# A change to a kernel

A Trainium2 kernel in raw Bass. Each change is traced through the code before it is run; then its result is given, and at the end why.

## The inputs

From the reference program:

~~~python
D_MODEL = 2048
BATCH = 1
SEQ = 256
DEPTH = 1
CHUNK = 64
QUERY_BLOCK = 128
SB_HEADS = 8
SB_HEAD_DIM = 128
MLA_HEADS = 8
MLA_NOPE_DIM = 128
MLA_ROPE_DIM = 64
MLA_V_DIM = 128
MLA_Q_RANK = 768
MLA_KV_RANK = 512
N_BRANCHES = 2
D_FF = -(-8 * D_MODEL // (3 * 256)) * 256
ROPE_THETA = 10000.0
NORM_EPS = 1e-6
NEG_INF = -1e30
SB_WIDTH = SB_HEADS * SB_HEAD_DIM
MLA_QK_DIM = MLA_NOPE_DIM + MLA_ROPE_DIM
IN_WIDTHS = [SB_WIDTH, SB_WIDTH, SB_WIDTH, MLA_Q_RANK, MLA_KV_RANK, MLA_ROPE_DIM, N_BRANCHES * D_MODEL]
D_IN = int(sum(IN_WIDTHS))
IN_OFFSETS = [int(o) for o in np.cumsum(IN_WIDTHS)[:-1]]
DEPTH_2 = 2
GRID_W = 64
N_MIXERS = 2
BLOCK_Q = 128
CHUNK_2 = 128
RMS_EPS = 1e-6
LN_EPS = 1e-5
A_HEADS = 16
A_KV_HEADS = 4
A_HEAD_DIM = D_MODEL // A_HEADS
A_GROUP = A_HEADS // A_KV_HEADS
A_WIDTH = A_HEADS * A_HEAD_DIM
A_KV_WIDTH = A_KV_HEADS * A_HEAD_DIM
A_IN = 2 * A_WIDTH + 2 * A_KV_WIDTH
R_HEADS = 8
R_QK_DIM = D_MODEL // R_HEADS
R_V_DIM = 2 * R_QK_DIM
def setup_inputs(seed=0):
    out = dict(first_inputs(seed))
    for name, value in second_inputs(seed + 1).items():
        if name != "x":
            out[name + "_2"] = value
    return out
def setup_inputs(seed=0):
    import zlib
    import numpy as np
    out = dict(_drawn_inputs(seed))
    spreads = {}
    factors = {'q_norm': 2.935, 'attn_q_gain_2': 8.0, 'attn_k_gain_2': 8.0}
    for name, (base, spread) in spreads.items():
        noise = np.random.default_rng([zlib.crc32(name.encode()), seed]).standard_normal(out[name].shape)
        drawn = base * np.exp(spread * noise) if base else spread * noise
        out[name] = __import__('jax').numpy.asarray(drawn.astype(out[name].dtype))
    for name, factor in factors.items():
        out[name] = (out[name] * factor).astype(out[name].dtype)
    return out
~~~

## The kernel

This version passes the check below. Parts that the changes do not touch are left out, as marked.

~~~python
from contextlib import ExitStack
import numpy as np
import concourse.bass as bass
from concourse import mybir
F32, F32R, I32 = mybir.dt.float32, mybir.dt.float32r, mybir.dt.int32
ALU = mybir.AluOpType
ACT = mybir.ActivationFunctionType
AX = mybir.AxisListType
ds = bass.ds
P = 128
T = 2
TOK = T * P
D = 2048
DK = D // P
SB_H, HD = 8, 128
MLA_H, ROPE, QK_DIM = 8, 64, 192
# ... lines 17 to 26 left out
R = 4
UE = 1024
CW = 512
UNITS = {}
# ... lines 31 to 34 left out
    UNITS[_name] = _n
    _n += _u
N_UNITS = _n
# ... lines 38 to 40 left out
def at_least(eng, sem, value):
    if not (isinstance(value, int) and value <= 0):
        eng.wait_ge(sem, value)
def repeat(eng, n, body, own=None, last=False):
    if own:
        own.enter()
    body(0)
    if own:
        own.measured()
    end = n - 1 if last else n
    if end > 1:
        with eng.Fori(1, end) as i:
            if own:
                own.at(i)
            body(i)
    if last:
        if own:
            own.at(n - 1)
        body(n - 1)
    if own:
        own.leave(n)
class Own:
    def __init__(self, eng, sem):
        self.eng, self.sem = eng, sem
        self.base, self.k, self.i, self.per = 0, 0, 0, 0
    def mark(self, instruction):
        instruction.then_inc(self.sem, 1)
        self.k += 1
# ... lines 69 to 86 left out
def slot_of(base, i, per):
    return base % R, base // R + i * (per // R), base + i * per
def build(nc, x, xT, positions, g_pre, w_in, b_gate, g_lat, w_uq, w_ukv, w_o_sb, w_o_mla, w_out, g_post_mix,
# ... lines 90 to 93 left out
    with ExitStack() as ctx:
# ... lines 95 to 97 left out
        def place(name, shape, dt, offset):
            n = 4
            for s in shape[1:]:
                n *= s
            assert offset + n <= lo_end + size, (name, offset + n - lo_end, size)
            return nc.alloc_sbuf_tensor_at(name, shape, dt, offset=offset)
        def put(name, shape, dt):
            t = place(name, shape, dt, top[0])
            n = 4
            for s in shape[1:]:
                n *= s
            top[0] += -(-n // 32) * 32
            return t
        raw = put("raw", [P, R, UE], F32)
        whi = put("whi", [P, R, UE], F32R)
        wlo = put("wlo", [P, R, UE], F32R)
# ... lines 114 to 117 left out
        ident = put("ident", [P, P], F32)
# ... lines 119 to 124 left out
        gffn_c = put("gffn_c", [P, DK], F32)
        glat_c = put("glat_c", [P, 10], F32)
        cos_m = put("cos_m", [P, T, ROPE], F32)
        sin_m = put("sin_m", [P, T, ROPE], F32)
        r1 = put("r1", [P, 2], F32)
        rlat = put("rlat", [P, 4], F32)
        r2 = put("r2", [P, 2], F32)
        ssum = put("ssum", [P, 16], F32)
# ... lines 133 to 139 stand in the diff
        rs_h = put("rs_h", [P, 16], F32)
        nmax = put("nmax", [P, 4, 2], F32)
        psum_ = put("psum_", [P, 4, 2], F32)
        prec = put("prec", [P, 4, 2], F32)
        stats = put("stats", [P, 2, 4, 6], F32)
        mv = put("mv", [P, 2, 2], F32)
        lg = put("lg", [P, 16], F32)
        h0 = -(-top[0] // 512) * 512
        h = place("h", [P, T, D], F32, h0)
        K = 1024
# ... lines 150 to 164 left out
        W = h0 + 86 * K
# ... lines 166 to 188 left out
        osh1 = place("osh1", [P, 4, TOK], F32R, h0 + 40 * K)
        osl1 = place("osl1", [P, 4, TOK], F32R, h0 + 44 * K)
        gbc1 = place("gbc1", [P, D], F32, W)
        tmp1 = place("tmp1", [P, D], F32, W + 8 * K)
        actT = place("actT", [P, 44, TOK], F32, h0 + 16 * K)
        osh2 = place("osh2", [P, 4, TOK], F32R, h0 + 60 * K)
        osl2 = place("osl2", [P, 4, TOK], F32R, h0 + 64 * K)
        gbc2 = place("gbc2", [P, D], F32, h0 + 68 * K)
        tmp2 = place("tmp2", [P, D], F32, h0 + 76 * K)
# ... lines 198 to 200 left out
        osh3 = place("osh3", [P, 4, TOK], F32R, h0 + 56 * K)
        osl3 = place("osl3", [P, 4, TOK], F32R, h0 + 60 * K)
# ... lines 203 to 225 left out
        rgT = place("rgT", [P, 32, TOK], F32, h0 + 76 * K)
        rt = place("rt", [P, CW], F32, h0 + 108 * K)
# ... lines 228 to 233 stand in the diff
        whole = [acc[:].rearrange("p a b c -> p (a b c)"), aux[:].rearrange("p a c -> p (a c)")]
        names = {}
        def sem(name):
            if name not in names:
                names[name] = ctx.enter_context(nc.semaphore(name))
            return names[name]
        landed = [sem(f"weights_landed{s}") for s in range(R)]
        hi_done, lo_done, used = sem("hi_done"), sem("lo_done"), sem("unit_used")
        consts, act_own, dve_own = sem("consts"), sem("act_own"), sem("dve_own")
        block = ctx.enter_context(nc.Block())
        @block.sync
        def _(sp):
            def load(base, i, per, src, width):
                slot, turn, n = slot_of(base, i, per)
# ... lines 248 to 252 left out
                sp.dma_start(dst, src).then_inc(landed[slot], 16)
# ... lines 254 to 257 left out
            def rows(name, n_kt, w):
                def body(i):
                    for k in range(2):
                        for half in range(2):
                            load(UNITS[name] + 2 * k + half, i, 4,
                                 w[ds(i * 2 * P + k * P, P), half * UE:(half + 1) * UE], UE)
                repeat(sp, n_kt // 2, body)
# ... lines 265 to 281 left out
            def up(i):
# ... lines 283 to 288 left out
            rows("aout", DK, a_w_out)
            def ret(i):
                cols = [i * CW, i * CW + 2048, i * 1024 + 4096, i * 1024 + 4608, i * 1024 + 8192, i * 1024 + 8704]
                for c, col in enumerate(cols):
                    chunk(UNITS["ret"] + 8 * c, i, 48, r_w_in, 8, col)
            repeat(sp, 4, ret)
# ... lines 295 to 301 stand in the diff
        def _(pool):
            def bring(name, pairs):
# ... lines 304 to 306 left out
            bring("consts", [(ident[:], c_ident), (gffn_c[:], g_ffn), (glat_c[:], g_lat),
                             (pos_i[:], positions), (invf[:], c_invf.partition_broadcast(P))])
            bring("masks", [(mask_raw[:, 0:P], c_ntri), (mask_raw[:, P:2 * P], c_nones),
                            (mask_raw[:, 2 * P:5 * P], c_mask_sb), (mask_raw[:, 5 * P:9 * P], c_mask_mla)])
# ... lines 311 to 331 stand in the diff
                              (dist[:, 0], c_dist_f.rearrange("(t p) n -> p t n", p=P)),
                              (dist[:, 1], c_dist_b.rearrange("(t p) n -> p t n", p=P)),
# ... lines 334 to 346 stand in the diff
                pe.matmul(dst, lh, rh, start=start, stop=False, skip_group_check=True)
                pe.matmul(dst, lh, rl, start=False, stop=False, skip_group_check=True)
                return pe.matmul(dst, ll, rh, start=False, stop=stop, skip_group_check=True)
            def unit(base, i, per, pair, kt0, restart=None, sh=xh, sl=xl, width=CW):
                slot, turn, n = slot_of(base, i, per)
                pe.wait_ge(lo_done, n + 1)
                for k in range(2):
                    for t in range(T):
                        tok = slice(t * P, (t + 1) * P)
# ... lines 356 to 358 left out
                last.then_inc(used, 1)
            def turn_blocks(src, blocks, bank0=0):
                for b in range(blocks):
                    for t in range(T):
# ... lines 363 to 392 stand in the diff
                        pe.wait_ge(sem(name + "_stage"), i * 4 + k + 3)
                        for half in range(2):
                            slot, turn, n = slot_of(UNITS[name] + 4 + 2 * k + half, i, 8)
                            pe.wait_ge(lo_done, n + 1)
                            for c in range(2):
                                for t in range(T):
                                    tok = slice(t * P, (t + 1) * P)
                                    cols = slice(c * CW, (c + 1) * CW)
                                    buf = (k + 2) % 4
# ... lines 402 to 410 stand in the diff
                at_least(pe, sem(name + "_cpA"), c)
                at_least(pe, sem(name + "_cpD"), c)
# ... lines 413 to 493 left out
            for c in range(4):
# ... lines 495 to 500 left out
                for u in range(2):
                    slot, turn, n = slot_of(UNITS["ukv"] + 2 * c + u, 0, 4)
                    pe.wait_ge(lo_done, n + 1)
                    for k in range(2):
                        for t in range(T):
                            tok = slice(t * P, (t + 1) * P)
# ... lines 507 to 563 left out
            def mla_logits(n, hh):
# ... lines 565 to 568 left out
                for t in range(T):
                    tok, keys = slice(t * P, (t + 1) * P), slice(0, (t + 1) * P)
                    cols = slice(t * TOK, t * TOK + (t + 1) * P)
# ... lines 572 to 614 left out
            def mix(i):
                for u in range(8):
                    if u % 4 == 0:
# ... lines 618 to 620 left out
                        at_least(pe, sem(f"mix_free{u // 4}"), i)
                    unit(UNITS["mix"] + u, i, 8, u // 4, 2 * u, MLA_H, yTh, yTl)
                    if u == 3 and not (isinstance(i, int) and i == 0):
                        mix_turn(i - 1)
            repeat(pe, 4, mix)
            def mix_turned():
# ... lines 627 to 655 stand in the diff
            def up_turn(j):
                pe.wait_ge(sem("up_dve"), j + 1)
                at_least(pe, sem("up_cpA"), j)
# ... lines 659 to 661 left out
            def up(i):
                first = isinstance(i, int) and i == 0
                at_least(pe, sem("up_act"), i)
                for u in range(4 if first else 0, 16):
                    if first and u in (4, 6):
                        pe.wait_ge(sem("ffn_xlo"), u // 2 + 5)
                    if u == 8:
                        at_least(pe, sem("up_dve"), i)
                    unit(UNITS["up"] + u, i, 16, u // 8, 2 * (u % 8))
                    if u == 3 and not (isinstance(i, int) and i == 0):
                        up_turn(i - 1)
            repeat(pe, 11, up)
            def up_turned():
# ... lines 675 to 681 stand in the diff
                at_least(pe, sem("a_cpA"), c)
                at_least(pe, sem("a_cpD"), c)
# ... lines 684 to 703 left out
            def ag_logits(n, e, kv):
                pe.wait_ge(sem("ag_q"), n + 1)
                at_least(pe, sem("ag_exp"), n - 1)
                for t in range(T):
                    tok = slice(t * P, (t + 1) * P)
# ... lines 709 to 719 left out
            def ag_values(n, kv):
                pe.wait_ge(sem("ag_pl"), n + 1)
                at_least(pe, sem("ag_o"), n)
                for t in range(T):
                    tok = slice(t * P, (t + 1) * P)
# ... lines 725 to 762 left out
            def ag_free(half):
# ... lines 764 to 769 left out
            def ag_turned():
                pe.wait_ge(sem("ag_exp"), 16)
# ... lines 772 to 778 stand in the diff
                at_least(pe, sem("r_qlo"), 2 * n)
                turn_blocks(s1, 4).then_inc(sem("r_ctr"), 1)
# ... lines 781 to 789 left out
            def r_out(i, hh):
                pe.wait_ge(sem("r_pl"), i * 2 + hh + 1)
                pe.wait_ge(sem("r_evD"), i * 6 + hh + 3)
                for t in range(T):
                    tok = slice(t * P, (t + 1) * P)
# ... lines 795 to 801 left out
            def ret(i):
# ... lines 803 to 829 left out
            def r_free(half):
                pe.wait_ge(sem("r_evA"), 23 + half)
                pe.wait_ge(sem("r_evD"), 23 + half)
# ... lines 833 to 840 left out
        def _(act):
            own = Own(act, act_own)
            A = nc.scalar.activation
            def split(base, i, per):
                slot, turn, n = slot_of(base + R, i, per)
# ... lines 846 to 853 stand in the diff
                    act.wait_ge(used, i * 8 + UNITS[name] + 2 * kt0 - 6)
                else:
                    act.wait_ge(used, UNITS[name] - 8)
                A(sh[:, kt0 % 4], src[:, kt] if isinstance(kt, int) else src[:, ds(kt, 1)].squeeze(1),
                      ACT.Copy).then_inc(sem(name + "_sthi"), 1)
            def rows(name, n_kt, src, sh, turned):
                base = UNITS[name]
                turned()
                for u in range(4):
                    split(base + u, 0, 4)
                for kt in (4, 5):
                    stage(name, src, sh, kt)
                def body(i, more=True):
                    for k in range(4):
                        for half in range(2):
                            split(base + 4 + 2 * k + half, i, 8)
                        if more or k < 2:
                            stage(name, src, sh, 6 + k, i)
                repeat(act, (n_kt - 4) // 4 - 1, body)
                body((n_kt - 4) // 4 - 1, more=False)
# ... lines 874 to 883 left out
            def x_hi(k):
                if k in pieces:
                    act.wait_ge(sem(f"x_in{pieces.index(k)}"), 16)
                A(xh[:, k], xT_raw[:, k], ACT.Copy, scale=gpre_c[:, k:k + 1]).then_inc(sem("x_hi"), 1)
# ... lines 888 to 903 left out
                act.wait_ge(sem(name + "_tr"), c + 1)
# ... lines 905 to 944 left out
            def lat_hi(blocks):
                for b in blocks:
                    act.wait_ge(sem("lat_tr"), b // 2 + 1)
                    A(latTh[:, b], aux[:, b // 2 % 4, (b % 2) * TOK:(b % 2 + 1) * TOK], ACT.Copy,
                      scale=glat_c[:, b:b + 1]).then_inc(sem("lat_hi"), 1)
# ... lines 950 to 1047 left out
            def mla_stage(n, hh, i):
                at_least(act, sem("mla_v"), n - 1)
                A(mqh[:, hh, 0], at(qnT, n), ACT.Copy)
                half = slice(hh * ROPE, (hh + 1) * ROPE)
# ... lines 1052 to 1109 left out
            def mix_turned():
# ... lines 1111 to 1114 left out
            def bank_ready(name, end, b):
                if b < 7:
                    act.wait_ge(sem("bank_done"), BANKED[name] + b + 1)
                else:
                    act.wait_ge(used, end)
            def squares(name, end, b):
                bank_ready(name, end, b)
                if b >= 4:
                    act.wait_ge(sem("ss_banks"), BANKED[name] // 7 * 8 + b - 3)
                A((s0, s1)[b % 4 // 2][:, b % 2], banks[b], ACT.Square,
                  accum_out=ssum[:, b:b + 1]).then_inc(sem("ss_banks"), 1)
            def hi_of_tile(name, t, b, gain=None):
                act.wait_ge(sem(name + "_tr"), 4 * t + b + 1)
                src, dst = banks[4 * t + b], xh[:, 4 * b:4 * b + 4, t * P:(t + 1) * P]
                if gain is None:
                    last = A(dst, src.rearrange("p (k n) -> p k n", k=4), ACT.Copy)
                else:
# ... lines 1132 to 1152 stand in the diff
                    act.wait_ge(sem("ss_ffn") if t else sem("ss_banks"), 2 if t else 8)
                    for half in range(2):
                        A((s0, s1)[half][:].rearrange("p a b -> p (a b)"), h[:, t, half * 1024:(half + 1) * 1024], ACT.Square,
                          accum_out=ssum[:, 8 + 2 * t + half:9 + 2 * t + half]).then_inc(sem("ss_ffn"), 1)
# ... lines 1157 to 1159 left out
            def up(i):
                for u in range(16):
# ... lines 1162 to 1169 left out
                    if u == 7:
                        if isinstance(i, int) and i == 0:
                            act.wait_ge(sem("dve_stage"), DVE_STAGE["r2"])
                        act.wait_ge(used, i * 16 + UNITS["up"] + 8)
                        for t in range(T):
                            last = A(s0[:, t], acc[:, 0, t], ACT.Silu, scale=r2[:, t:t + 1])
                        last.then_inc(sem("up_act"), 1)
            repeat(act, 11, up, last=True)
            def up_turned():
                up_cp(10)
# ... lines 1180 to 1186 stand in the diff
                A(s0[:, 0], acc[:, pair, 0], ACT.Copy).then_inc(sem("a_evA"), 1)
            def a_sq(c):
# ... lines 1189 to 1203 left out
            for c in range(4, 6):
# ... lines 1205 to 1210 left out
                else:
                    act.wait_ge(used, UNITS["aqkv"] + 48)
# ... lines 1213 to 1216 left out
            def ag_exp(n, e):
                act.wait_ge(sem("ag_max"), n + 1)
                at_least(act, sem("ag_ptr"), n - 1)
                for t in range(T):
                    last = A(ap_[:, e % 2, t], aux[:, e % 2, t * TOK:(t + 1) * TOK], ACT.Exp,
                             bias=nmax[:, e, t:t + 1], accum_out=psum_[:, e, t:t + 1])
# ... lines 1223 to 1230 left out
            def ag_silu(g, pair):
                act.wait_ge(used, g * 8 + UNITS["ag"] + 8)
# ... lines 1233 to 1267 left out
            repeat(act, 2, ag, last=True)
            ag_silu(3, 1)
            def ag_turned():
                ag_cp(3, aux[:, 0])
# ... lines 1272 to 1278 stand in the diff
                A(lg[:], lg[:], ACT.Ln, scale=-1.0, bias=1.0).then_inc(sem("act_stage"), 1)
            def r_ev(i, c):
                act.wait_ge(used, i * 48 + 8 * (c + 1) + UNITS["ret"])
                if c == 0:
                    A(s0[:, 0], acc[:, 0, 0], ACT.Copy).then_inc(sem("r_evA"), 1)
                elif c == 1:
                    at_least(act, sem("r_rot"), i * 2 + 1)
                    A(s0[:, 0], acc[:, 1, 0], ACT.Copy, scale=R_QK ** -0.5).then_inc(sem("r_evA"), 1)
# ... lines 1287 to 1307 left out
            def ret(i):
# ... lines 1309 to 1332 left out
            repeat(act, 4, ret, last=True)
            def r_turned():
                r_gcp(7)
# ... lines 1336 to 1345 stand in the diff
            V = nc.vector
            def f32(x_):
                return x_.bitcast(F32)
# ... lines 1349 to 1352 left out
            def split(base, i, per):
                slot, turn, n = slot_of(base + R, i, per)
# ... lines 1355 to 1362 stand in the diff
                if kt0 >= 4:
                    dve.wait_ge(used, i * 8 + UNITS[name] + 2 * kt0 - 6)
                else:
                    dve.wait_ge(used, UNITS[name] - 8)
                V.tensor_tensor(sl[:, kt0 % 4], at(src, kt), f32(sh[:, kt0 % 4]), ALU.subtract).then_inc(sem(name + "_stage"), 1)
            def rows(name, n_kt, src, sh, sl, turned):
                base = UNITS[name]
                turned()
                for u in range(4):
                    split(base + u, 0, 4)
                for kt in (4, 5):
                    stage(name, src, sh, sl, kt)
                def body(i, more=True):
                    for k in range(4):
                        for half in range(2):
                            split(base + 4 + 2 * k + half, i, 8)
                        if more or k < 2:
                            stage(name, src, sh, sl, 6 + k, i)
                repeat(dve, (n_kt - 4) // 4 - 1, body)
                body((n_kt - 4) // 4 - 1, more=False)
# ... lines 1383 to 1390 left out
            def rsqrt_one(c, meanwhile):
                v, y, t_, ti, vh = (x_[:, c:c + 1] for x_ in (rs_v, rs_y, rs_t, rs_i, rs_h))
                own.mark(V.tensor_scalar(ti, v.bitcast(I32), 1, None, ALU.logical_shift_right))
                own.step(V.tensor_scalar(vh, v, -0.5, None, ALU.mult))
                seeded = V.tensor_scalar(y.bitcast(I32), ti, -1.0, RSQRT_SEED, ALU.mult, ALU.add)
                for n in range(3):
                    own.mark(seeded if n == 0 else V.scalar_tensor_tensor(y, t_, 1.5, y, ALU.add, ALU.mult))
                    ready = own.now()
                    meanwhile(n)
                    dve.wait_ge(dve_own, ready)
                    own.step(V.scalar_tensor_tensor(t_, y, vh, y, ALU.mult, ALU.mult))
                own.mark(V.scalar_tensor_tensor(y, t_, 1.5, y, ALU.add, ALU.mult))
                meanwhile(3)
                own.wait()
# ... lines 1405 to 1423 left out
                dve.wait_ge(sem(name + "_tr"), c + 1)
# ... lines 1425 to 1593 left out
            def mla_stage(n, hh, i):
                dve.wait_ge(sem("mla_sthi"), n + 1)
                V.tensor_tensor(mql[:, hh, 0], at(qnT, n), f32(mqh[:, hh, 0]), ALU.subtract)
                half = slice(hh * ROPE, (hh + 1) * ROPE)
# ... lines 1598 to 1641 left out
            def mix(i):
# ... lines 1643 to 1656 left out
                dve.wait_ge(used, i * 8 + UNITS["mix"] + 8)
# ... lines 1658 to 1661 left out
                V.tensor_tensor(s0[:], s0[:], s1[:], ALU.add).then_inc(sem("mix_dve"), 1)
            repeat(dve, 4, mix, last=True)
            def mix_turned():
# ... lines 1665 to 1668 left out
            def bank_ready(name, end, b):
                if b < 7:
                    dve.wait_ge(sem("bank_done"), BANKED[name] + b + 1)
                else:
                    dve.wait_ge(used, end)
            def lo_of_tile(name, t, b, gain=None):
                dve.wait_ge(sem(name + "_xhi"), 4 * t + b + 1)
                src, tok = banks[4 * t + b], slice(t * P, (t + 1) * P)
                if gain is None:
                    last = V.tensor_tensor(xl[:, 4 * b:4 * b + 4, tok], src.rearrange("p (k n) -> p k n", k=4),
                                           f32(xh[:, 4 * b:4 * b + 4, tok]), ALU.subtract)
                else:
                    for k in range(4):
                        kt = 4 * b + k
# ... lines 1683 to 1701 stand in the diff
                    for b in range(4):
# ... lines 1703 to 1712 stand in the diff
                own.step(V.tensor_scalar(rs_v[:, 0:2], ssum[:, 0:2], 1.0 / D, EPS, ALU.mult, ALU.add))
                rsqrt(2)
                own.step(V.tensor_copy(r2[:], rs_y[:, 0:2]))
                V.tensor_copy(mark[:], rs_y[:, 0:1]).then_inc(sem("dve_stage"), 1)
# ... lines 1717 to 1719 left out
            def up(i):
# ... lines 1721 to 1729 left out
                dve.wait_ge(used, i * 16 + UNITS["up"] + 16)
                dve.wait_ge(sem("up_act"), i + 1)
                for t in range(T):
                    last = V.scalar_tensor_tensor(s0[:, t], acc[:, 1, t], r2[:, t:t + 1], s0[:, t], ALU.mult, ALU.mult)
                last.then_inc(sem("up_dve"), 1)
            repeat(dve, 11, up, last=True)
            def up_turned():
                up_cp(10)
                dve.wait_ge(sem("up_cpA"), 11)
# ... lines 1739 to 1745 stand in the diff
                own.mark(V.tensor_tensor(cgs[:, 2 * w], ctab[:, 0], gain.broadcast_to([P, T, HD]), ALU.mult))
                for q in range(4):
                    other = q ^ 1
                    own.mark(V.tensor_tensor(cgs[:, 2 * w + 1, :, 32 * q:32 * q + 32], ctab[:, 1, :, 32 * q:32 * q + 32],
                                             gain[:, :, 32 * other:32 * other + 32].broadcast_to([P, T, 32]), ALU.mult))
            own.wait()
            def a_ev(c, pair, done):
                dve.wait_ge(used, done)
# ... lines 1754 to 1836 left out
            def ag(i):
                for c in range(2):
# ... lines 1839 to 1844 left out
                    V.tensor_tensor(kvl[:, c, 1].rearrange("p (t d) -> p t d", t=T), av[:, :, ds(g * HD, HD)],
                                    f32(kvh[:, c, 1]).rearrange("p (t d) -> p t d", t=T),
                                    ALU.subtract).then_inc(sem("ag_kv"), 1)
# ... lines 1848 to 1868 left out
            def ag_turned():
# ... lines 1870 to 1872 left out
                V.tensor_copy(mark[:], rs_y[:, 0:1]).then_inc(sem("dve_stage"), 1)
# ... lines 1874 to 1876 left out
            def add_layer_norm(product, end, tab, done, name=None):
                def cols(x_, b):
                    return x_[:, b * CW:(b + 1) * CW]
                def added(t, b):
                    bank_ready(product, end, 4 * t + b)
                    own.mark(V.scalar_tensor_tensor(cols(h[:, t], b), cols(h[:, t], b), float(ALPHA), banks[4 * t + b],
                                                    ALU.mult, ALU.add))
# ... lines 1884 to 1904 stand in the diff
                        V.scalar_tensor_tensor(cols(h[:, t], b), cols(h[:, t], b), rs_y[:, t:t + 1], cols(tab[:, 1], b),
                                               ALU.mult, ALU.add).then_inc(sem(done), 1)
                if name:
                    for b in range(4):
                        lo_of_tile(name, 1, b)
            dve.wait_ge(sem("gains_in"), 64)
            add_layer_norm("aout", UNITS["ret"], lng1, "attn_done", "r")
            def r_ev(i, c):
                dve.wait_ge(used, i * 48 + 8 * (c + 1) + UNITS["ret"])
# ... lines 1914 to 1918 left out
                elif c < 4:
                    dve.wait_ge(sem("r_evA"), i * 6 + c + 1)
                    V.tensor_tensor(rvl[:, c - 2], acc[:, c % 2], f32(rvh[:, c - 2]), ALU.subtract).then_inc(sem("r_evD"), 1)
# ... lines 1922 to 1932 left out
            def r_decay_arg(n, hh):
                head = n
                own.step(V.tensor_scalar(dmat[:, hh], dist[:, 0], at2(lg, head), None, ALU.mult))
                V.scalar_tensor_tensor(dmat[:, hh], dist[:, 1], at2(lg, head + 8), dmat[:, hh], ALU.mult,
                                       ALU.add).then_inc(sem("r_dexp"), 1)
            def at2(t_, n):
                return t_[:, n:n + 1] if isinstance(n, int) else t_[:, ds(n, 1)]
            def r_qlo(n, which):
                for b in range(2):
                    dve.wait_ge(sem("r_qhi"), n * 2 + b + 1)
                    V.tensor_tensor(flat(rql[:, which, 2 * b:2 * b + 2]), aux[:, b],
                                    f32(flat(rqh[:, which, 2 * b:2 * b + 2])), ALU.subtract).then_inc(sem("r_qlo"), 1)
# ... lines 1945 to 1969 left out
            def ret(i):
# ... lines 1971 to 2016 left out
            dve.wait_ge(sem("gains_in"), 96)
# ... lines 2018 to 2026 left out
        rows, keys = t * P + np.arange(P)[:, None], np.arange(TOK)[None, :]
        mask_mla[:, t] = np.where(keys // 64 <= rows // 64, 0, BIG)
    half = ROPE // 2
# ... lines 2030 to 2074 left out
~~~

## The check

Each version is built for the chip and then run in the instruction-level simulator with its race detector on. The run must end, and the outputs must be finite and agree with the reference within bounds. A version can fail by a data race, a semaphore race, a deadlock, NaN or inf, wrong values, a read of memory that it has not written, or a refusal by the build. The simulator fills memory that was never written with NaN and refuses most reads of bytes that still belong to an earlier tile.

## Change 1, to the kernel above

~~~diff
--- before.py
+++ after.py
@@ -133,7 +133,6 @@
         rs_v = put("rs_v", [P, 16], F32)
         rs_y = put("rs_y", [P, 16], F32)
         rs_t = put("rs_t", [P, 16], F32)
-        shift = put("shift", [P, 1], F32)
         warm = put("warm", [P, 2], F32)
         mark = put("mark", [P, 1], F32)
         rs_i = put("rs_i", [P, 16], I32)
@@ -228,6 +227,28 @@
         osh4 = place("osh4", [P, 4, TOK], F32R, h0 + 16 * K)
         osl4 = place("osl4", [P, 4, TOK], F32R, h0 + 20 * K)
         lng2 = place("lng2", [P, 2, D], F32, h0 + 32 * K)
+        apart = {}
+        def set_apart(first, places):
+            for j, at_kb in enumerate(places):
+                apart[first + j] = place(f"apart{first + j}", [P, 2, UE], F32R, h0 + at_kb * K)
+        set_apart(UNITS["up"] - 2 * R, (48, 56, 64, 72))
+        set_apart(UNITS["aqkv"] - 2 * R, (84, 92, 100, 16))
+        set_apart(UNITS["ret"] - 2 * R, (16, 24, 32, 80))
+        set_apart(N_UNITS - 2 * R, (24, 48, 56, 64))
+        set_apart(UNITS["up"], (102, 16, 24, 32))
+        set_apart(UNITS["aqkv"], (24, 32, 40, 48))
+        set_apart(UNITS["ret"], (88, 96, 40, 48))
+        def halves(slot, n):
+            if isinstance(n, int) and n in apart:
+                return apart[n][:, 0], apart[n][:, 1]
+            return whi[:, slot], wlo[:, slot]
+        def used_first(n):
+            if isinstance(n, int):
+                if n in apart:
+                    return 0
+                if n - R in apart:
+                    return n - 2 * R + 1
+            return n - R + 1
         acc = ctx.enter_context(nc.psum_tensor("acc", [P, 2, T, CW], F32))
         aux = ctx.enter_context(nc.psum_tensor("aux", [P, 4, CW], F32))
         banks = [acc[:, 0, 0], acc[:, 0, 1], acc[:, 1, 0], acc[:, 1, 1], aux[:, 0], aux[:, 1], aux[:, 2], aux[:, 3]]
@@ -295,7 +316,7 @@
             rows("rout", 32, r_w_out)
             for n in range(4 * T):
                 t, cols = n // 4, slice(n % 4 * CW, (n % 4 + 1) * CW)
-                sp.wait_ge(sem("result" if t else "result0"), n % 4 + 1)
+                sp.wait_ge(sem("result"), n + 1)
                 sp.dma_start(out[t * P:(t + 1) * P, cols], h[:, t, cols]).then_inc(sem("stored"), 16)
             sp.wait_ge(sem("stored"), 16 * 4 * T)
         @block.gpsimd
@@ -311,21 +332,14 @@
             pool.wait_ge(sem("dve_stage"), DVE_STAGE["mla_end"])
             pool.dma_start(h[:], x.rearrange("(t p) n -> p t n", p=P)).then_inc(sem("x_again"), 16)
             bring("gains_in", [(gbc1[:], g_post_mix.partition_broadcast(P))])
-            def lo_between(phase):
-                for u in range(4):
-                    slot, turn, n = slot_of(UNITS[phase] + u, 0, R)
-                    pool.wait_ge(hi_done, n + 1)
-                    nc.gpsimd.tensor_tensor(wlo[:, slot], raw[:, slot], whi[:, slot].bitcast(F32),
-                                            ALU.subtract).then_inc(lo_done, 1)
-            lo_between("up")
+            pool.wait_ge(used, UNITS["up"])
             bring("gains_in", [(gbc2[:], g_post_ffn.partition_broadcast(P))])
-            lo_between("aqkv")
+            pool.wait_ge(used, UNITS["aqkv"])
             bring("tables_in", [(gtab[:, 0], a_q_gain.partition_broadcast(P)), (gtab[:, 1], a_k_gain.partition_broadcast(P)),
                               (ctab[:, 0], c_cos_a.rearrange("(t p) n -> p t n", p=P)),
                               (ctab[:, 1], c_sin_a.rearrange("(t p) n -> p t n", p=P))])
             pool.wait_ge(sem("dve_stage"), DVE_STAGE["attn_end"])
             bring("gains_in", [(lng1[:, 0], ln_gain[0].partition_broadcast(P)), (lng1[:, 1], ln_bias[0].partition_broadcast(P))])
-            lo_between("ret")
             pool.wait_ge(sem("attn_done"), 5)
             bring("tables_in", [(rcs[:, 0], c_cos_r.rearrange("(t p) n -> p t n", p=P)),
                               (rcs[:, 1], c_sin_r.rearrange("(t p) n -> p t n", p=P)),
@@ -334,13 +348,6 @@
                               (lg[:], r_decay.partition_broadcast(P))])
             pool.wait_ge(sem("dve_stage"), DVE_STAGE["ret_end"])
             bring("gains_in", [(lng2[:, 0], ln_gain[1].partition_broadcast(P)), (lng2[:, 1], ln_bias[1].partition_broadcast(P))])
-            pool.wait_ge(sem("gains_in"), 96)
-            for b in range(4):
-                cols = slice(b * CW, (b + 1) * CW)
-                pool.wait_ge(sem("scaled"), b + 1)
-                nc.gpsimd.tensor_tensor(h[:, 0, cols], h[:, 0, cols], lng2[:, 0, cols], ALU.mult).then_inc(sem("gained"), 1)
-                pool.wait_ge(sem("gained"), b + 1)
-                nc.gpsimd.tensor_tensor(h[:, 0, cols], h[:, 0, cols], lng2[:, 1, cols], ALU.add).then_inc(sem("result0"), 1)
         @block.tensor
         def _(pe):
             def three(dst, lh, ll, rh, rl, start, stop):
@@ -363,30 +370,36 @@
                         last = pe.transpose(aux[:, bank0 + b // 2, (b % 2) * TOK + t * P:(b % 2) * TOK + (t + 1) * P],
                                             src[:, t, b * P:(b + 1) * P], ident[:])
                 return last
-            def rows(name, n_kt, sh, sl, free, turned):
-                def by_tile(i):
+            def turn_block(t, b, done, name):
+                pe.wait_ge(sem(done), 4 * t + b + 1)
+                for j in range(4):
+                    last = pe.transpose(banks[4 * t + b][:, j * P:(j + 1) * P],
+                                        h[:, t, (4 * b + j) * P:(4 * b + j + 1) * P], ident[:])
+                last.then_inc(sem(name + "_tr"), 1)
+            def turn_after(bank, blocks, done, name):
+                for b in blocks.get(bank, ()):
+                    turn_block(0, b, done, name)
+            def rows(name, n_kt, sh, sl, free, turned, meanwhile=None):
+                def by_tile():
                     for t in range(T):
                         tok = slice(t * P, (t + 1) * P)
                         for half in range(2):
-                            if i == 0 and t == 0:
+                            if t == 0:
                                 free(half)
                             for c in range(2):
                                 cols = slice(c * CW, (c + 1) * CW)
                                 for k in range(2):
-                                    slot, turn, n = slot_of(UNITS[name] + 4 * i + 2 * k + half, 0, 4)
+                                    slot, turn, n = slot_of(UNITS[name] + 2 * k + half, 0, 4)
                                     if t == 0 and c == 0:
-                                        pe.wait_ge(sem(name + "_stage"), i * 2 + k + 1)
+                                        pe.wait_ge(sem(name + "_stage"), k + 1)
                                         pe.wait_ge(lo_done, n + 1)
-                                    buf = (2 * i + k) % 4
-                                    last = three(banks[4 * t + 2 * half + c], sh[:, buf, tok], sl[:, buf, tok],
-                                                 whi[:, slot, cols], wlo[:, slot, cols], start=i == 0 and k == 0, stop=False)
+                                    last = three(banks[4 * t + 2 * half + c], sh[:, k, tok], sl[:, k, tok],
+                                                 whi[:, slot, cols], wlo[:, slot, cols], start=k == 0, stop=False)
                                     if t == 1 and c == 1 and k == 0:
                                         last.then_inc(used, half + 1)
                                 if (t, half, c) == (1, 1, 1):
                                     last.then_inc(used, 1)
-                                elif i:
-                                    last.then_inc(sem("bank_done"), 1)
-                        if i == 0 and t == 0:
+                        if t == 0:
                             turned()
                 def body(i):
                     for k in range(4):
@@ -402,9 +415,44 @@
                                     last = three(banks[4 * t + 2 * half + c], sh[:, buf, tok], sl[:, buf, tok],
                                                  whi[:, slot, cols], wlo[:, slot, cols], start=False, stop=False)
                             last.then_inc(used, 1)
-                by_tile(0)
-                repeat(pe, (n_kt - 4) // 4, body)
-                by_tile(n_kt // 2 - 1)
+                def half_body():
+                    for k in range(2):
+                        kt = n_kt - 6 + k
+                        pe.wait_ge(sem(name + "_stage"), kt + 1)
+                        for half in range(2):
+                            slot, turn, n = slot_of(UNITS[name] + 2 * kt + half, 0, 4)
+                            pe.wait_ge(lo_done, n + 1)
+                            for c in range(2):
+                                for t in range(T):
+                                    tok = slice(t * P, (t + 1) * P)
+                                    cols = slice(c * CW, (c + 1) * CW)
+                                    last = three(banks[4 * t + 2 * half + c], sh[:, kt % 4, tok], sl[:, kt % 4, tok],
+                                                 whi[:, slot, cols], wlo[:, slot, cols], start=False, stop=False)
+                            last.then_inc(used, 1)
+                def deep():
+                    for t in range(T):
+                        tok = slice(t * P, (t + 1) * P)
+                        for half in range(2):
+                            for c in range(2):
+                                cols = slice(c * CW, (c + 1) * CW)
+                                for kt in range(n_kt - 4, n_kt):
+                                    slot, turn, n = slot_of(UNITS[name] + 2 * kt + half, 0, 4)
+                                    hi, lo = halves(slot, n)
+                                    if t == 0 and c == 0:
+                                        pe.wait_ge(sem(name + "_stage"), kt + 1)
+                                        pe.wait_ge(lo_done, n + 1)
+                                    last = three(banks[4 * t + 2 * half + c], sh[:, kt % 4, tok], sl[:, kt % 4, tok],
+                                                 hi[:, cols], lo[:, cols], start=False, stop=False)
+                                if (t, half, c) == (1, 1, 1):
+                                    last.then_inc(used, 2 * R)
+                                else:
+                                    last.then_inc(sem("bank_done"), 1)
+                                if t == 1 and meanwhile:
+                                    meanwhile(2 * half + c)
+                by_tile()
+                repeat(pe, (n_kt - 8) // 4, body)
+                half_body()
+                deep()
             def turned(name, c):
                 pe.wait_ge(sem(name + "_evA"), c + 1)
                 pe.wait_ge(sem(name + "_evD"), c + 1)
@@ -627,29 +675,24 @@
                 mix_turn(3)
                 pe.wait_ge(sem("mix_cpA"), 4)
                 pe.wait_ge(sem("mix_cpD"), 4)
-            rows("out", DK, osh1, osl1, lambda half: pe.wait_ge(sem(f"mix_free{half}"), 4), mix_turned)
-            def turn_tile(t, done, name):
-                for b in range(4):
-                    pe.wait_ge(sem(done), 4 * t + b + 1)
-                    for j in range(4):
-                        last = pe.transpose(banks[4 * t + b][:, j * P:(j + 1) * P],
-                                            h[:, t, (4 * b + j) * P:(4 * b + j + 1) * P], ident[:])
-                    last.then_inc(sem(name + "_tr"), 1)
+            rows("out", DK, osh1, osl1, lambda half: pe.wait_ge(sem(f"mix_free{half}"), 4), mix_turned,
+                 lambda bank: turn_after(bank, {1: (0, 1), 2: (2, 3)}, "mixer_done", "ffn"))
             def first_units(name, phase, done):
-                turn_tile(0, done, name)
                 for t in range(T):
                     if t == 1:
-                        turn_tile(1, done, name)
+                        for b in range(4):
+                            turn_block(1, b, done, name)
                     tok = slice(t * P, (t + 1) * P)
                     for u in range(4):
                         slot, turn, n = slot_of(UNITS[phase] + u, 0, 4)
+                        hi, lo = halves(slot, n)
                         if t == 0:
                             pe.wait_ge(lo_done, n + 1)
                         if u % 2 == 0:
                             pe.wait_ge(sem(name + "_xlo"), 4 * t + u // 2 + 1)
                         for k in range(2):
                             last = three(acc[:, 0, t], xh[:, 2 * u + k, tok], xl[:, 2 * u + k, tok],
-                                         whi[:, slot, k * CW:(k + 1) * CW], wlo[:, slot, k * CW:(k + 1) * CW],
+                                         hi[:, k * CW:(k + 1) * CW], lo[:, k * CW:(k + 1) * CW],
                                          start=u == 0 and k == 0, stop=False)
                         if t == 1:
                             last.then_inc(used, 1)
@@ -675,7 +718,8 @@
                 up_turn(10)
                 pe.wait_ge(sem("up_cpA"), 11)
                 pe.wait_ge(sem("up_cpD"), 11)
-            rows("down", 44, osh2, osl2, lambda half: pe.wait_ge(sem("up_dve" if half else "up_act"), 11), up_turned)
+            rows("down", 44, osh2, osl2, lambda half: pe.wait_ge(sem("up_dve" if half else "up_act"), 11), up_turned,
+                 lambda bank: turn_after(bank, {1: (0, 1), 2: (2, 3)}, "ffn_done", "a"))
             first_units("a", "aqkv", "ffn_done")
             def a_turn(c):
                 pe.wait_ge(sem("a_rot"), c + 1)
@@ -772,7 +816,8 @@
                 ag_turn(3, aux)
                 pe.wait_ge(sem("ag_cpA"), 4)
                 pe.wait_ge(sem("ag_cpD"), 4)
-            rows("aout", DK, osh3, osl3, ag_free, ag_turned)
+            rows("aout", DK, osh3, osl3, ag_free, ag_turned,
+                 lambda bank: turn_after(bank, {2: (0, 1, 2, 3)}, "attn_done", "r"))
             first_units("r", "ret", "attn_done")
             def r_turn(n):
                 pe.wait_ge(sem("r_rot"), n + 1)
@@ -846,8 +891,8 @@
                 if isinstance(n, int) and n >= N_UNITS:
                     return
                 act.wait_ge(landed[slot], 16 * (turn + 1))
-                at_least(act, used, n - R + 1)
-                A(whi[:, slot], raw[:, slot], ACT.Copy).then_inc(hi_done, 1)
+                at_least(act, used, used_first(n))
+                A(halves(slot, n)[0], raw[:, slot], ACT.Copy).then_inc(hi_done, 1)
             def stage(name, src, sh, kt0, i=0):
                 kt = i * 4 + kt0
                 if kt0 >= 4:
@@ -1132,21 +1177,24 @@
                     for k in range(4):
                         last = A(dst[:, k], src[:, k * P:(k + 1) * P], ACT.Copy, scale=gain[:, 4 * b + k:4 * b + k + 1])
                 last.then_inc(sem(name + "_xhi"), 1)
-            def between(product, name, phase, gain=None, normed=True):
-                for b in range(8 if normed else 0):
-                    squares(product, UNITS[phase], b)
-                    if b == 5:
-                        split(UNITS[phase] - R, 0, R)
-                if not normed:
-                    split(UNITS[phase] - R, 0, R)
-                split(UNITS[phase] - R + 1, 0, R)
+            def between(product, n_kt, name, phase, gain=None, normed=True):
+                act.wait_ge(sem(product + "_stage"), n_kt)
                 for b in range(4):
+                    split(UNITS[phase] - R + b, 0, R)
+                    if normed:
+                        squares(product, UNITS[phase], b)
+                for b in range(4):
+                    if normed and b == 0:
+                        squares(product, UNITS[phase], 4)
+                        squares(product, UNITS[phase], 5)
+                    if normed and b == 2:
+                        squares(product, UNITS[phase], 6)
                     hi_of_tile(name, 0, b, gain)
-                    if b < 2:
-                        split(UNITS[phase] - R + b + 2, 0, R)
+                if normed:
+                    squares(product, UNITS[phase], 7)
                 for b in range(4):
                     hi_of_tile(name, 1, b, gain)
-            between("out", "ffn", "up", gffn_c)
+            between("out", DK, "ffn", "up", gffn_c)
             def h_squares():
                 for t in range(T):
                     act.wait_ge(sem("mixer_done"), 4 * t + 4)
@@ -1180,7 +1228,7 @@
                 act.wait_ge(sem("up_cpA"), 11)
                 act.wait_ge(sem("up_cpD"), 11)
             rows("down", 44, actT, osh2, up_turned)
-            between("down", "a", "aqkv")
+            between("down", 44, "a", "aqkv")
             def a_ev(c, pair, done):
                 act.wait_ge(used, done)
                 at_least(act, sem("a_rot"), c)
@@ -1272,7 +1320,7 @@
                 act.wait_ge(sem("ag_cpA"), 4)
                 act.wait_ge(sem("ag_cpD"), 4)
             rows("aout", DK, agT, osh3, ag_turned)
-            between("aout", "r", "ret", normed=False)
+            between("aout", DK, "r", "ret", normed=False)
             def log_decays():
                 act.wait_ge(sem("tables_in"), 144)
                 own.step(A(lg[:], lg[:], ACT.Exp, scale=-float(np.log(2.0))))
@@ -1336,10 +1384,6 @@
                 act.wait_ge(sem("r_gcpA"), 8)
                 act.wait_ge(sem("r_gcpD"), 8)
             rows("rout", 32, rgT, osh4, r_turned)
-            act.wait_ge(sem("shift_in"), 1)
-            for b in range(4):
-                cols = slice(b * CW, (b + 1) * CW)
-                A(h[:, 0, cols], h[:, 0, cols], ACT.Identity, scale=rs_y[:, 0:1], bias=shift[:, 0:1]).then_inc(sem("scaled"), 1)
         @block.vector
         def _(dve):
             own = Own(dve, dve_own)
@@ -1355,8 +1399,9 @@
                 if isinstance(n, int) and n >= N_UNITS:
                     return
                 dve.wait_ge(hi_done, n + 1)
-                at_least(dve, used, n - R + 1)
-                V.tensor_tensor(wlo[:, slot], raw[:, slot], f32(whi[:, slot]), ALU.subtract).then_inc(lo_done, 1)
+                at_least(dve, used, used_first(n))
+                hi, lo = halves(slot, n)
+                V.tensor_tensor(lo, raw[:, slot], f32(hi), ALU.subtract).then_inc(lo_done, 1)
             def stage(name, src, sh, sl, kt0, i=0):
                 kt = i * 4 + kt0
                 dve.wait_ge(sem(name + "_sthi"), kt + 1)
@@ -1683,19 +1728,15 @@
                         last = V.scalar_tensor_tensor(xl[:, kt, tok], src[:, k * P:(k + 1) * P], gain[:, kt:kt + 1],
                                                       f32(xh[:, kt, tok]), ALU.mult, ALU.subtract)
                 last.then_inc(sem(name + "_xlo"), 1)
-            def add_normed(n_before, name, gain_row, tmp, done, gain=None):
+            def add_normed(n_before, name, phase, gain_row, tmp, done, gain=None):
                 def cols(x_, b):
                     return x_[:, b * CW:(b + 1) * CW]
-                for t in range(T):
-                    for b in range(4):
-                        dve.wait_ge(sem("ss_banks"), n_before + 4 * t + b + 1)
-                        if t == 1:
-                            dve.wait_ge(sem(done), b + 1)
-                        own.mark(V.tensor_tensor(cols(tmp, b), banks[4 * t + b], cols(gain_row, b), ALU.mult))
-                        if t == 1 and b:
-                            lo_of_tile(name, 0, b - 1, gain)
+                def gained(t, b):
+                    dve.wait_ge(sem("ss_banks"), n_before + 4 * t + b + 1)
                     if t == 1:
-                        lo_of_tile(name, 0, 3, gain)
+                        dve.wait_ge(sem(done), b + 1)
+                    own.mark(V.tensor_tensor(cols(tmp, b), banks[4 * t + b], cols(gain_row, b), ALU.mult))
+                def added(t):
                     own.step(V.tensor_reduce(rs_t[:, 8 + t:9 + t], ssum[:, 4 * t:4 * t + 4], AX.X, ALU.add))
                     own.step(V.tensor_scalar(rs_v[:, t:t + 1], rs_t[:, 8 + t:9 + t], 1.0 / D, EPS, ALU.mult, ALU.add))
                     rsqrt_one(t, lambda b: None)
@@ -1703,10 +1744,20 @@
                         V.scalar_tensor_tensor(cols(h[:, t], b), cols(tmp, b), rs_y[:, t:t + 1], cols(h[:, t], b),
                                                ALU.mult, ALU.add).then_inc(sem(done), 1)
                 for b in range(4):
+                    split(UNITS[phase] - R + b, 0, R)
+                    gained(0, b)
+                added(0)
+                for b in range(3):
+                    gained(1, b)
+                    lo_of_tile(name, 0, b, gain)
+                lo_of_tile(name, 0, 3, gain)
+                gained(1, 3)
+                added(1)
+                for b in range(4):
                     lo_of_tile(name, 1, b, gain)
             dve.wait_ge(sem("x_again"), 16)
             dve.wait_ge(sem("gains_in"), 16)
-            add_normed(0, "ffn", gbc1, tmp1, "mixer_done", gffn_c)
+            add_normed(0, "ffn", "up", gbc1, tmp1, "mixer_done", gffn_c)
             def ffn_norm():
                 dve.wait_ge(sem("ss_ffn"), 4)
                 own.step(V.tensor_tensor(ssum[:, 0:2], ssum[:, 8:12:2], ssum[:, 9:13:2], ALU.add))
@@ -1739,7 +1790,7 @@
                 dve.wait_ge(sem("up_cpD"), 11)
             rows("down", 44, actT, osh2, osl2, up_turned)
             dve.wait_ge(sem("gains_in"), 32)
-            add_normed(8, "a", gbc2, tmp2, "ffn_done")
+            add_normed(8, "a", "aqkv", gbc2, tmp2, "ffn_done")
             dve.wait_ge(sem("tables_in"), 64)
             for w in range(2):
                 gain = gtab[:, w:w + 1]
@@ -1884,21 +1935,18 @@
                     return own.now()
                 for t in range(T):
                     for b in range(4):
+                        if t == 0 and name:
+                            split(end - R + b, 0, R)
+                        if t == 1 and b == 3 and name:
+                            lo_of_tile(name, 0, 3)
                         ready = added(t, b)
-                        if t == 1 and b and name:
-                            lo_of_tile(name, 0, b - 1)
                         dve.wait_ge(dve_own, ready)
                         own.mark(V.bn_stats(stats[:, t, b], cols(h[:, t], b)))
-                    if t == 1 and name:
-                        lo_of_tile(name, 0, 3)
+                        if t == 1 and b < 3 and name:
+                            lo_of_tile(name, 0, b)
                     own.wait()
                     own.step(V.bn_aggr(mv[:, t], stats[:, t].rearrange("p a b -> p (a b)")))
                     own.step(V.tensor_scalar(rs_v[:, t:t + 1], mv[:, t, 1:2], LN_EPS, None, ALU.add))
-                    if t == 0 and not name:
-                        rsqrt_one(0, lambda b: None)
-                        V.scalar_tensor_tensor(shift[:], mv[:, 0, 0:1], -1.0, rs_y[:, 0:1], ALU.mult,
-                                               ALU.mult).then_inc(sem("shift_in"), 1)
-                        continue
                     rsqrt_one(t, lambda b: own.mark(V.scalar_tensor_tensor(
                         cols(h[:, t], b), cols(h[:, t], b), mv[:, t, 0:1], cols(tab[:, 0], b), ALU.subtract, ALU.mult)))
                     for b in range(4):
~~~

### Trace

1. Hunks in order.
 - Allocation: `shift` goes; `apart` adds 28 tiles of 8 KiB each, plus `halves` and `used_first`.
 - sync: stores wait on one `result` count, 1 to 8.
 - gpsimd: the `lo_between` subtractions and the final gain pass go; two waits on `used` come in.
 - tensor: `by_tile` runs once, and `half_body`, `deep`, `turn_block` and `meanwhile` are new; `first_units` reads through `halves`.
 - scalar: `split` takes `halves` and `used_first`; `between` is reordered; the `scaled` tail goes.
 - vector: `split` likewise; `add_normed` and `add_layer_norm` do the lo splits and are reordered.

2. Does `rows` still cover every k-tile once?
 - n_kt=16: `by_tile` takes kt 0,1; `(16-8)//4`=2 bodies take kt 2..9; `half_body` starts at `n_kt - 6` and takes 10,11; `deep` takes 12..15.
 - n_kt=44: 0,1; nine bodies 2..37; 38,39; 40..43.
 - n_kt=32: 0,1; 2..25; 26,27; 28..31.

 `used` for 16: `by_tile` gives 1+2+1=4, bodies 16, `half_body` 4, `deep` `2 * R`=8, in all 32 = 2·16. `deep` gives 7 `bank_done` per call, which fits `b < 7` in `bank_ready` and the `// 7 * 8` in `squares`. The bank index 4t+2half+c rises 0..7 in issue order. The counts hold.

3. Do producer and consumer name the same tile? Scalar's last body for n_kt=16 is i=2, an int, so `split(base + 4 + 2k + half, 2, 8)` gives n=base+24..31. Units 24..27 are `UNITS["up"] - 2R` onward, hence apart; 28..31 go to the ring. For 44, i=9 gives 80..87 of 88; for 32, i=6 gives 56..63 of 64. `deep` computes an int n through `slot_of(..., 0, 4)` and calls `halves`. For the next phase's first four, `split(UNITS[phase] - R + b, 0, R)` gives n=UNITS[phase]+b, and `first_units` reads it through `halves`. In `up`, PE's first trip starts at u=4, so no ring read of units 0..3 remains.

4. Is the ring reused too early? n=base+28 has n-R apart, so it waits `used >= n - 2R + 1` = base+21, which means unit 20 is finished; `half_body` increments once per unit. n=base+31 waits for 24, the end of `half_body`. n=up+4 waits for up-3, which only `deep`'s final +8 satisfies. n=up+8 falls back to n-3. A unit index from a register takes the n-R+1 wait, which is stronger. TensorE matmuls complete in order by the Trainium skill's TensorE page, so one increment on the last matmul covers all eight units.

5. Do the apart tiles collide with live tiles, in KiB from h0?
 - out: up-8 at 48..80, up at 102..110 and 16..40. `osh1`/`osl1` are 40..48, `gbc1` and `tmp1` 86..102, h 0..16. Disjoint.
 - down: aqkv-8 at 84..108 and 16..24; aqkv at 24..56. `osh2`/`osl2` 60..68, `gbc2` 68..76, `tmp2` 76..84. `actT` is 16..60, so 16..24 is its kt 0..7. That tile is written in trip 9 after `stage` for kt 42 has waited `used >= base+78`, so kt 0..7 were staged and consumed. The 24..56 writes follow `act.wait_ge(sem(product + "_stage"), n_kt)`, which ends Vector's reads too.
 - aout: ret-8 at 16..40 and 80..88; ret at 88..104 and 40..56; `osh3`/`osl3` are 56..64.
 - rout: 24..32 and 48..72; `osh4`/`osl4` 16..24, `lng2` 32..48, `rgT` 76..108. Disjoint.

 The highest end is 110, the same as `rt` at 108+2, so `place`'s assertion is met. Where `gtab`, `ctab`, `cgs`, `rcs`, `dist`, `lng1`, `agT` and the source of out lie is left out.

6. Does a removed pool step leave a transfer too early? `gbc2` at 68..76 overlaps apart up-8 at 64..80; `pool.wait_ge(used, UNITS["up"])` comes after `deep` has read them. `gtab` waits for `used >= UNITS["aqkv"]`, which frees aqkv-8 but not 24..56; its place is unseen. The second tables wait on `attn_done` 5, which ends aout's `deep` but not `first_units`' reads of 40..56 and 88..104; again the places are unseen. `gains_in` still runs 16, 32, 64, 96.

7. Can the transposes inside `deep` deadlock? For ffn: Vector does split b then `gained(0, b)`, needing `ss_banks` b+1; Scalar does split b then `squares(b)`, needing only PE banks 0..3. `added(0)` gives `mixer_done` 1..4. PE finishes bank 5, turns blocks 0,1, finishes bank 6, turns 2,3, finishes bank 7. Scalar: squares 4,5; hi 0,1; squares 6; hi 2,3; squares 7. Squares 6 needs bank 6, which comes after turns 0,1 and not after any hi. Vector: `gained(1,0)`, lo 0, `gained(1,1)`, lo 1, `gained(1,2)`, lo 2, lo 3, `gained(1,3)`. Its last needs `ss_banks` 8, after hi 3, which needs only turn 3. No cycle.

8. The aout case turns all four blocks after bank 6, needing `attn_done` 4. Vector gives these in t=0 from banks 0..3. At t=1, b=3 it runs lo 3 before `added(1, 3)`; hi 3 needs turn 3, which comes before bank 7. This runs through.

9. PSUM overlap? A turn into bank b waits for `done` b+1. In `add_normed` every `gained(0, *)`, and through `ss_banks` every square of banks 0..3, precedes that; in `add_layer_norm` every `added(0, *)` does. Second-tile turns need `done` 5..8, after all of banks 4..7 were read. `first_units` writes bank 0 after `_xlo` 1, when lo 0 has left it, and bank 1 at t=1 after `_xlo` 5. Scalar's hi and Vector's lo on one bank are ordered by `_xhi`.

10. Vector's own hazards: `tmp` is rewritten at t=1 only after `wait_ge(sem(done), b + 1)`. In the layer norm `dve.wait_ge(dve_own, ready)` still precedes `bn_stats`. `ssum` columns are covered by `ss_banks`.

11. The tail: with the `continue` gone, t=0 also increments `done`, so `result` reaches 8 from one engine and `result >= n + 1` matches store n in order. That call's arguments are left out. The sites shown for `shift_in`, `scaled`, `gained` and `result0` are removed on both sides. Operands are legal: Scalar writes F32R as before, and Vector's inputs start at partition 0.

12. Weighing: counts, bank order and wait chains close. The riskiest new access is PE reading the apart first units while tables arrive; for the unit of down's `deep` at 16..24 over `actT` the stage wait on `used` closes the overlap, and for the tables the deciding placements are unseen. Placements that skip 56..60 and 64..80 look chosen around live tiles. The forecast is a pass, with a data race through an unseen placement as the remaining risk.

Verdict before the run: it passes the check (chance of passing: 80 in 100).

### Result

The version passed the check.

## Why change 1 passed

A near version failed with a data race:

~~~text
PsumBankConflict: PSUM bank conflict (core 0): Activation READ(acc) and the earlier DVE READ(acc) both use PSUM bank 0, partitions 0-31, and nothing orders them: the earlier instruction is DVE instruction #538 and engine Activation is only synchronized with DVE instructions through #535.
Prior Instruction I-14789 : DVE TensorTensor wait:S[bank_done]>=1 out=[dt.float32@tmp1_126_set:[[2048, 128], [1, 512]]] in=[dt.float32@acc_set:[[2048, 128], [1, 512]], dt.float32@gbc1_125_set:[[2048, 128], [1, 512]]] op=AluOpType.mult  update:S[dve_own]++1
[cut]
~~~

From that version to this one:

~~~diff
--- before.py
+++ after.py
@@ -1729,14 +1729,13 @@
                                                       f32(xh[:, kt, tok]), ALU.mult, ALU.subtract)
                 last.then_inc(sem(name + "_xlo"), 1)
-            def add_normed(product, n_before, name, phase, gain_row, tmp, done, gain=None):
+            def add_normed(n_before, name, phase, gain_row, tmp, done, gain=None):
                 def cols(x_, b):
                     return x_[:, b * CW:(b + 1) * CW]
                 def gained(t, b):
-                    bank_ready(product, UNITS[phase], 4 * t + b)
+                    dve.wait_ge(sem("ss_banks"), n_before + 4 * t + b + 1)
                     if t == 1:
                         dve.wait_ge(sem(done), b + 1)
                     own.mark(V.tensor_tensor(cols(tmp, b), banks[4 * t + b], cols(gain_row, b), ALU.mult))
                 def added(t):
-                    dve.wait_ge(sem("ss_banks"), n_before + 4 * t + 4)
                     own.step(V.tensor_reduce(rs_t[:, 8 + t:9 + t], ssum[:, 4 * t:4 * t + 4], AX.X, ALU.add))
                     own.step(V.tensor_scalar(rs_v[:, t:t + 1], rs_t[:, 8 + t:9 + t], 1.0 / D, EPS, ALU.mult, ALU.add))
@@ -1759,5 +1758,5 @@
             dve.wait_ge(sem("x_again"), 16)
             dve.wait_ge(sem("gains_in"), 16)
-            add_normed("out", 0, "ffn", "up", gbc1, tmp1, "mixer_done", gffn_c)
+            add_normed(0, "ffn", "up", gbc1, tmp1, "mixer_done", gffn_c)
             def ffn_norm():
                 dve.wait_ge(sem("ss_ffn"), 4)
@@ -1792,5 +1791,5 @@
             rows("down", 44, actT, osh2, osl2, up_turned)
             dve.wait_ge(sem("gains_in"), 32)
-            add_normed("down", 8, "a", "aqkv", gbc2, tmp2, "ffn_done")
+            add_normed(8, "a", "aqkv", gbc2, tmp2, "ffn_done")
             dve.wait_ge(sem("tables_in"), 64)
             for w in range(2):
~~~

The place where the near version broke was two engines reading one PSUM bank. In `between`, Scalar's `squares` reads `banks[b]`, and in `add_normed` Vector's `gained` multiplies the same bank. A wait on PE's `bank_done` by both readers would not order one against the other. The passing version keeps `dve.wait_ge(sem("ss_banks"), n_before + 4 * t + b + 1)` in `gained`. `ss_banks` is incremented by the Square itself, so the multiply starts after Scalar's read has completed.

The near version put `bank_ready(product, UNITS[phase], 4 * t + b)` there and waited on `ss_banks` only in `added`, which protects `ssum` but not the bank. Its message shows this: I-14789, a DVE multiply of `acc` by `gbc1` with `wait:S[bank_done]>=1`, against an Activation read of bank 0 with nothing ordering them. The Activation instruction is cut off; it is likely the Square of `banks[0]`.

The deciding rule is in the message and in the Trainium skill's PSUM page: two engines on one bank and quadrant collide, Scalar read against Vector read included. The kernel before the change held the same `ss_banks` wait. The transposed banks are kept apart by `_xhi` between Scalar and Vector. `add_layer_norm` may use `bank_ready`, because aout's `between` has `normed=False` and issues no Square.

On a chip. No chip run of this version is shown, and a pass in the simulator leaves that open.

The trace in hindsight. The forecast was right. Steps 7 and 9 carried the protection: `gained(0, b)` "needing `ss_banks` b+1", and squares ordered "through `ss_banks`". The trace used that wait for the deadlock check and for PE's transposes, and never asked whether Square and `gained` could read one bank together, which is where the near version failed. Step 12 ranked another access as riskiest. Steps 5, 6 and 11 rested on left-out placements and call arguments, and step 12's remark that placements "look chosen" was a guess; the pass settles those doubts for the simulator only.

To carry over. When a change reorders two engines that both read a PSUM bank, check that something orders the second reader after the first reader's read, as the wait on the first reader's own increment (`ss_banks`) does here; a shared wait on the matmul's "bank ready" count orders neither reader against the other.
